# A change to a kernel

A Trainium2 kernel in raw Bass. Each change is traced through the code before it is run; then its result is given, and at the end why.

## The inputs

From the reference program:

~~~python
D_MODEL = 2048
BATCH = 1
SEQ = 256
DEPTH = 2
MIX_WIDTH = D_MODEL
SWA_WIDTH = MIX_WIDTH // 2
DN_WIDTH = MIX_WIDTH - SWA_WIDTH
HEAD_DIM = 64
N_Q_HEADS = SWA_WIDTH // HEAD_DIM
KV_GROUP = 8
N_KV_HEADS = N_Q_HEADS // KV_GROUP
WINDOW = 128
BLOCK = 128
ROPE_THETA = 10000.0
DN_HEAD_DIM = 128
DN_HEADS = DN_WIDTH // DN_HEAD_DIM
CONV_WIDTH = 4
CHUNK = 64
N_EXPERTS = 16
N_GROUPS = 4
EXPERTS_PER_GROUP = N_EXPERTS // N_GROUPS
TOP_K = 2
D_EXPERT = D_MODEL // 4
ALPHA = (2 * DEPTH) ** 0.25
BETA_INIT = (8 * DEPTH) ** -0.25
LN_EPS = 1e-5
RMS_EPS = 1e-6
SWA_KV_DIM = N_KV_HEADS * HEAD_DIM
DN_QKV_DIM = 3 * DN_WIDTH
PROJ_SIZES = (SWA_WIDTH, SWA_KV_DIM, SWA_KV_DIM, DN_QKV_DIM, DN_WIDTH, DN_HEADS, DN_HEADS)
PROJ_DIM = sum(PROJ_SIZES)
kernel_name = "hymba_swa_sink_gdn_grouped_moe_deepnorm"
_drawn_inputs = setup_inputs
def setup_inputs(seed: int = 0) -> dict:
    key = jax.random.key(seed)
    ks = jax.random.split(key, 20)
    f32 = jnp.float32
    def nrm(k, shape, scale):
        return jax.random.normal(k, shape, f32) * scale
    x = nrm(ks[0], (BATCH, SEQ, D_MODEL), 1.0)
    positions = jnp.broadcast_to(jnp.arange(SEQ, dtype=jnp.int32), (BATCH, SEQ))
    w_in = nrm(ks[1], (DEPTH, D_MODEL, PROJ_DIM), D_MODEL ** -0.5)
    attn_sinks = nrm(ks[2], (DEPTH, N_Q_HEADS), 0.5)
    conv_w = nrm(ks[3], (DEPTH, CONV_WIDTH, DN_QKV_DIM), CONV_WIDTH ** -0.5)
    a_log = jnp.log(jax.random.uniform(ks[4], (DEPTH, DN_HEADS), f32, 1.0, 16.0))
    dt = jnp.exp(jax.random.uniform(ks[5], (DEPTH, DN_HEADS), f32, math.log(1e-3), math.log(1e-1)))
    dt_bias = dt + jnp.log(-jnp.expm1(-dt))
    dn_norm_w = 1.0 + nrm(ks[6], (DEPTH, DN_HEAD_DIM), 0.02)
    w_out = nrm(ks[7], (DEPTH, MIX_WIDTH, D_MODEL), MIX_WIDTH ** -0.5 * BETA_INIT)
    ln1_g = 1.0 + nrm(ks[8], (DEPTH, D_MODEL), 0.02)
    ln1_b = nrm(ks[9], (DEPTH, D_MODEL), 0.02)
    router_w = nrm(ks[10], (D_MODEL, N_EXPERTS), D_MODEL ** -0.5)
    router_bias = nrm(ks[11], (N_EXPERTS,), 0.01)
    w_gate = nrm(ks[12], (DEPTH, N_EXPERTS, D_MODEL, D_EXPERT), D_MODEL ** -0.5)
    w_up = nrm(ks[13], (DEPTH, N_EXPERTS, D_MODEL, D_EXPERT), D_MODEL ** -0.5)
    w_down = nrm(ks[14], (DEPTH, N_EXPERTS, D_EXPERT, D_MODEL), D_EXPERT ** -0.5 * BETA_INIT)
    ln2_g = 1.0 + nrm(ks[15], (DEPTH, D_MODEL), 0.02)
    ln2_b = nrm(ks[16], (DEPTH, D_MODEL), 0.02)
    return {"x": x, "positions": positions, "w_in": w_in, "attn_sinks": attn_sinks,
            "conv_w": conv_w, "a_log": a_log, "dt_bias": dt_bias, "dn_norm_w": dn_norm_w,
            "w_out": w_out, "ln1_g": ln1_g, "ln1_b": ln1_b, "router_w": router_w,
            "router_bias": router_bias, "w_gate": w_gate, "w_up": w_up, "w_down": w_down,
            "ln2_g": ln2_g, "ln2_b": ln2_b}
def setup_inputs(seed=0):
    import zlib
    import numpy as np
    out = dict(_drawn_inputs(seed))
    spreads = {}
    factors = {'attn_sinks': 4.108, 'dn_norm_w': 3.969}
    for name, (base, spread) in spreads.items():
        noise = np.random.default_rng([zlib.crc32(name.encode()), seed]).standard_normal(out[name].shape)
        drawn = base * np.exp(spread * noise) if base else spread * noise
        out[name] = jnp.asarray(drawn.astype(out[name].dtype))
    for name, factor in factors.items():
        out[name] = (out[name] * factor).astype(out[name].dtype)
    return out
~~~

## The kernel

This version passes the check below. Parts that the changes do not touch are left out, as marked.

~~~python
from contextlib import ExitStack
import numpy as np
import concourse.bass as bass
from concourse import mybir
F32 = mybir.dt.float32
F32R = mybir.dt.float32r
I32 = mybir.dt.int32
ACT = mybir.ActivationFunctionType
ALU = mybir.AluOpType
AX = mybir.AxisListType
P = 128
WINDOW = 128
# ... lines 13 to 17 left out
SLOTS = 64
# ... lines 19 to 22 left out
        self.sem, self.per = sem, per
    def at(self, turn, n):
        return turn * self.per + n
class Steps:
    def __init__(self, eng, counted, turn):
        self.eng, self.counted, self.turn, self.n = eng, counted, turn, 0
    def do(self, ins):
        self.n += 1
        return ins.then_inc(self.counted.sem, 1)
    def sync(self):
        self.eng.wait_ge(self.counted.sem, self.counted.at(self.turn, self.n))
    def link(self, ins):
        self.do(ins)
        self.sync()
    def close(self):
        if self.counted.per != self.n:
            raise ValueError(f"{self.counted.sem.name} takes {self.n} steps a turn, not {self.counted.per}")
# ... lines 40 to 44 left out
def trunk(nc, x_in, positions, w_in, attn_sinks, conv_w, a_log, dt_bias, dn_norm_w, w_out, ln1_g, ln1_b,
          router_w, router_bias, w_gate, w_up, w_down, ln2_g, ln2_b, out):
    depth, D, proj_dim = w_in.shape
    T = x_in.shape[1]
    NT = T // P
    KC = D // P
# ... lines 51 to 57 left out
    n_exp = router_w.shape[1]
    F = w_gate.shape[3]
    FC = F // P
    EPG = n_exp // N_GROUPS
    EXTRA = 2 * T // SLOTS
    TURNS = n_exp + EXTRA
# ... lines 64 to 66 left out
    PANEL = 512
    PIECE = 4 * PANEL
# ... lines 69 to 77 left out
    N_IN = len(IN_PANELS)
    N_OUT = D // PANEL
    MIX_PIECES = 4 * (N_IN - 1 + N_OUT)
# ... lines 81 to 86 left out
    ORDER += [(i, j) for j in (2, 3) for i in (N_IN, N_IN + 1)]
    ORDER += [(i, j) for i in (N_IN + 2, N_IN + 3) for j in range(4)]
    assert len(ORDER) == MIX_PIECES
# ... lines 90 to 97 stand in the diff
    PAIR_OF_BANKS.update({i: (0, 1) if i % 2 else (2, 3) for i in range(3, 9)})
    FAST_BANKS = {1: (1, 2, 3, 6), 2: (0, 1, 2, 3), 9: (0, 1, 2, 3), 13: (2, 3, 0, 1)}
    PRODUCTS = [("P1", 0, 0), ("P2", 1, 0), ("P6", 1, 1), ("P5", 2, 0), ("P7", 2, 1), ("P4", 3, 1), ("P3", 3, 0)]
    FIRST_IN_BANK = ("P1", "P2", "P5", "P4")
    EXP_SLOTS = 12
    PAIR_PIECES = 24
    EXTRA_SLOTS, FIRST = 3, 4
    LEAD = EXP_SLOTS + EXTRA_SLOTS
    LEAD_SLOTS = list(range(1, EXP_SLOTS + EXTRA_SLOTS)) + [0]
    FIRST_ONCE = (12, 13, 14, 15)
    LEAD_ORDER = [g for g in range(2 * PAIR_PIECES) if g not in FIRST_ONCE]
    LEAD_HOME = {g: LEAD_SLOTS[i % LEAD] for i, g in enumerate(LEAD_ORDER)}
# ... lines 110 to 116 stand in the diff
    N_FLAGS = 3 * n_exp
    AB_AT, TAPS_AT, COLS_AT = T, T + 64, T + 64 + 12 * n_dn
    assert COLS_AT + 2 * depth * KC <= PANEL
    ctx = ExitStack()
    with ctx:
        def sb(name, shape, dt=F32):
            return ctx.enter_context(nc.sbuf_tensor(name, shape, dt))
        def signal(name, per):
            return Signal(ctx.enter_context(nc.semaphore(name)), per)
        ring = sb("ring", [P, RING + 2, PIECE])
        x_nat = sb("x_nat", [P, NT, D])
# ... lines 128 to 135 left out
        acc = mix_acc[:, :].rearrange("p (t d) -> p t d", t=NT)
# ... lines 137 to 150 left out
        hid_t = region_a[:, 2 * PANEL:3 * PANEL].rearrange("p (f s) -> p f s", f=FC)
        y_hi = nc.alloc_sbuf_tensor_at("y_hi", [P, D], F32R, offset=region_a_at + 4 * 1792)
# ... lines 153 to 155 left out
        scat = scat_rows[:, :].rearrange("p (t c) -> p t c", t=NT)
# ... lines 157 to 177 left out
        ln_par = region_cd[:, 0:2 * D].rearrange("p (g d) -> p g d", g=2)
# ... lines 179 to 209 left out
        ident = sb("ident", [P, P])
# ... lines 211 to 220 left out
        before = sb("before", [P, EPG, EPG])
# ... lines 222 to 258 left out
        mean_var = sb("mean_var", [P, NT, 2])
        ln2_cols = sb("ln2_cols", [P, 2, depth, KC])
        ln2_rows = region_b[0:2 * depth * KC, 0:P]
        ln_s = sb("ln_s", [P, 3, NT])
# ... lines 263 to 271 left out
        hot_e = route_tmp[:, 2 * EXTRA * N_FLAGS:].rearrange("p (j e) -> p j e", j=EXTRA)
        ext = sb("ext", [P, 3, EXTRA])
        slot_of = sb("slot_of", [P, NT, TURNS + 2])
        gate_of = sb("gate_of", [P, NT, TURNS + 2])
        pairs_f = sb("pairs_f", [P, 1])
        pairs = sb("pairs", [P, depth + 1], I32)
# ... lines 278 to 284 stand in the diff
        rout_loaded = signal("rout_loaded", 0)
        x_loaded = [signal(f"x_loaded{t}", 0) for t in range(NT)]
# ... lines 287 to 291 left out
        ring_free = signal("ring_free", 0)
        landed = [signal(f"landed{i}", 0) for i in range(EXP_SLOTS)]
# ... lines 294 to 374 left out
        shift_ready = signal("shift_ready", 2)
        cols_loaded = signal("cols_loaded", 0)
        cols_read = signal("cols_read", 0)
        final_steps = signal("final_steps", 0)
        final_ready = signal("final_ready", 0)
        final_norm = signal("final_norm", 0)
# ... lines 381 to 390 left out
        route_ready = signal("route_ready", 1)
        route_seen = signal("route_seen", 1)
# ... lines 393 to 399 stand in the diff
        gateup_done = signal("gateup_done", 2)
        scat_put = signal("scat_put", 8)
        scat_added = signal("scat_added", 8)
        scat_ready = signal("scat_ready", 1)
# ... lines 404 to 407 left out
        down_done = signal("down_done", 4)
        hi_ready = signal("hi_ready", 4)
        y_ready = signal("y_ready", 4)
        stored = signal("stored", 0)
# ... lines 412 to 415 left out
        w_down_v = w_down.rearrange("l e (f p) d -> (l e) p f d", p=P)
# ... lines 417 to 423 left out
        exp_slot = [x_t[:, 0:PIECE]] + [region_b[:, n * PIECE:(n + 1) * PIECE] for n in range(3)] + [conv_sq[:, :]]
# ... lines 425 to 431 left out
        def lead_before(g):
            home = LEAD_HOME[g] if g < 2 * PAIR_PIECES else g % EXP_SLOTS
# ... lines 434 to 436 left out
        def _(pool):
            s = Steps(pool, pool_steps, 0)
            def select(ap, op, fill, base, pattern):
                s.link(pool.affine_select(out=ap, in_=ap, compare_op=op, fill=fill, base=base,
# ... lines 441 to 446 stand in the diff
                s.do(pool.memset(inv_freq[:, i:i + 1], float(f)))
            s.sync()
            select(ident[:, :], ALU.not_equal, 1.0, 0, [[-1, P]])
# ... lines 450 to 511 left out
            def combine(l, f, j):
# ... lines 513 to 519 left out
                pool.tensor_tensor(t1, b12, b11, ALU.subtract).then_inc(combined_ready.sem, 1)
                pool.wait_ge(combined_ready.sem, combined_ready.at(l, 4 * m + 1))
                pool.tensor_tensor(t2, b22, t1, ALU.subtract).then_inc(combined_ready.sem, 1)
                pool.tensor_tensor(b12, b22, b12, ALU.subtract).then_inc(combined_ready.sem, 1)
                pool.wait_ge(combined_ready.sem, combined_ready.at(l, 4 * m + 2))
                pool.tensor_tensor(t4, b21, t2, ALU.subtract).then_inc(combined_ready.sem, 1)
            for l in range(depth):
                for f in range(2, N_FAST):
# ... lines 528 to 536 stand in the diff
                pool.tensor_tensor(part, part, b, ALU.add).then_inc(final_added.sem, 1)
        @block.sync
        def _(sp):
# ... lines 540 to 544 left out
            for t in range(NT):
                sp.dma_start(x_nat[:, t, :], x_in[0, t * P:(t + 1) * P, :]).then_inc(x_loaded[t].sem, 16)
                for j in (2 * t, 2 * t + 1):
                    load_kv(0, j)
            for w, a in enumerate((ln2_g, ln2_b)):
                sp.dma_start(ln2_rows[w * depth * KC:(w + 1) * depth * KC, :], a.rearrange("l (k p) -> (l k) p", p=P))\
                    .then_inc(cols_loaded.sem, 16)
            sp.wait_ge(consts.sem, 1)
            def load(n, counted, src):
# ... lines 554 to 571 stand in the diff
                for n in (8, 9):
                    sp.wait_ge(ring_free.sem, counted + (EXP_SLOTS + 52 - 55))
                    expert_piece(n, experts, lead_home(n))
                for n in range(4, 7):
                    sp.wait_ge(ring_free.sem, counted + (n + 6))
                    expert_piece(n, experts, lead_home(n))
# ... lines 578 to 584 left out
                for n in (10, 18):
                    expert_piece(n, experts, lead_home(n))
            def lead_piece(g, counted, ended, l):
                pair, n = g // PAIR_PIECES, g % PAIR_PIECES
                user = lead_before(g)[-1]
                user_pair, user_n = user // PAIR_PIECES, user % PAIR_PIECES
# ... lines 591 to 618 stand in the diff
                    if i < N_IN:
                        c0 = IN_PANELS[i][1]
                        load(n, first, w_in_v[bass.ds(l, 1), :, 4 * j:4 * j + 4, c0:c0 + PANEL]
# ... lines 622 to 626 left out
                    if (i, j) == (1, 3):
# ... lines 628 to 637 left out
                        for dst, src in ((sinks, attn_sinks), (a_log_b, a_log), (dt_b, dt_bias), (dn_w, dn_norm_w)):
                            sp.dma_start(dst[:, :], row(src)).then_inc(small_loaded.sem, 16)
# ... lines 640 to 649 left out
                first_e = first + (MIX_PIECES - 1)
                first_pair(first_e, (l * n_exp, l * n_exp + 1), l)
                for g in range(LEAD + FIRST, 3 * PAIR_PIECES):
                    if g < 2 * PAIR_PIECES + EXP_SLOTS:
                        lead_piece(g, first_e, pairs0, l)
                    else:
# ... lines 656 to 690 stand in the diff
            def transposes(g, src, dst):
                for j in range(4):
                    last = pe.transpose(dst[:, j * P:(j + 1) * P], src(j), ident[:, :])
                return last
# ... lines 695 to 697 left out
            def turn_x(g, rnd, dst):
                t, c = g // 4, 4 * (g % 4)
                transposes(g, lambda j: x_nat[:, t, (c + j) * P:(c + j + 1) * P], dst).then_inc(xt_done.sem, 1)
            for l in range(depth):
                pairs0 = pairs1 if l else 0
                def arrived(n):
# ... lines 704 to 710 left out
                def settle(m):
                    if owed[0]:
                        m.then_inc(ring_free.sem, owed[0])
# ... lines 714 to 729 left out
                def k_step(i, k, tiles=(0, 1)):
# ... lines 731 to 770 left out
                    elif kk == 3 and kind != "kv":
                        m.then_inc(ring_free.sem, 1)
                def fast_unit(i, j, name):
                    f = FAST.index(i)
                    m, n = 4 * f + j, ORDER.index((i, j))
                    src, added, sums = (xT, 2, x_sums) if i < N_IN else (mixT, 4, mix_sums)
# ... lines 777 to 802 left out
                    for a in range(2):
                        mm = pe.matmul(o, lhs[:, a, :], rhs[:, a, :], start=(j == a == 0 and name in FIRST_IN_BANK),
# ... lines 805 to 993 left out
                for half in range(2):
# ... lines 995 to 1033 left out
                    def in_quarters(out_of, lhs_of, rhs_of):
                        for h in range(HALF):
                            for swap in range(2):
                                for t in range(NT):
                                    rows = blocks[(t + swap) % 2]
# ... lines 1039 to 1170 left out
                def scatter(i, pieces=range(8)):
                    for n in pieces:
                        t, c = n // 4, n % 4
                        if n >= 6:
                            pe.wait_ge(scat_added.sem, scat_added.at(i + l, 1 if n == 6 else 5))
                        pe.matmul(bank[SCATTER_BANKS[n]][:, :], scat[:, t, :], y_hi[:, c * PANEL:(c + 1) * PANEL],
                                  start=True, stop=False)
                        pe.matmul(bank[SCATTER_BANKS[n]][:, :], scat[:, t, :], y_lo[:, c * PANEL:(c + 1) * PANEL],
                                  start=False, stop=True).then_inc(scat_put.sem, 1)
                spin(6, 4)
                pe.wait_ge(pick2_ready.sem, pairs0 + (l + 1))
                gather()
# ... lines 1183 to 1200 stand in the diff
                    if l or turn == 2:
                        uses = pe.snap(uses)
                    def weights(n):
                        return lead_home(turn * PAIR_PIECES + n)[0] if turn < 2 else exp_slot[n % EXP_SLOTS]
                    def here(n):
                        if turn == 2:
                            pe.wait_ge(landed[n % EXP_SLOTS].sem, (uses + (n // EXP_SLOTS + 1)) * 16)
                            return
                        g = turn * PAIR_PIECES + n
                        home, use = LEAD_HOME[g], len(lead_before(g)) + 1
                        if home < EXP_SLOTS:
                            pe.wait_ge(landed[home].sem, (uses + use) * 16)
                        else:
                            pe.wait_ge(lead_landed[home].sem, lead_landed[home].at(l, use) * 16)
                    for w in range(2):
                        for j in range(4):
# ... lines 1217 to 1221 left out
                            for kk in range(4):
                                k = 4 * j + kk
                                for e in range(2):
                                    rows = slice(e * SLOTS, (e + 1) * SLOTS)
# ... lines 1226 to 1229 left out
                                    if k == 0 and w == 1 and e == 0:
                                        m.then_inc(ring_free.sem, 2)
                            m.then_inc(*((ring_free.sem, 2) if j < 3 else (gateup_done.sem, 1)))
                    pe.wait_ge(scat_ready.sem, q + (l + 1))
                    for t in range(NT):
                        m = pe.transpose(bank[0][:, t * P:(t + 1) * P], pick2[:, t, :], ident[:, :])
                        if t == 0:
                            m.then_inc(ring_free.sem, 2)
# ... lines 1238 to 1246 left out
                    if not first:
                        scatter(q, [5])
                    for f in range(FC):
                        m = pe.transpose(bank[2][:, f * P:(f + 1) * P], hid_n[:, f * P:(f + 1) * P], ident[:, :])
                    m.then_inc(hidt_done.sem, 1)
# ... lines 1252 to 1279 stand in the diff
                        for home in range(EXP_SLOTS):
                            pe.sem_inc(landed[home].sem, 16 * (4 - LEAD_USES[home]))
                    pe.wait_ge(pick2_ready.sem, q + (l + 2))
                    gather()
                last_pair = pe.value_load(last_pairs[0:1, bass.ds(l, 1)], min_val=n_exp // 2 - 1,
                                          max_val=depth * TURNS // 2)
# ... lines 1286 to 1291 left out
        def _(act):
            act.wait_ge(consts.sem, 1)
            def take_x(layer, t):
                for g in (4 * t, 4 * t + 1):
                    act.wait_ge(xt_done.sem, xt_done.at(layer, g + 1))
                    src = bank[XT_BANKS[0][g]]
# ... lines 1298 to 1300 left out
                    else:
                        for j in range(4):
                            c = g % 4 * 4 + j
                            m = act.activation(xT[:, c, t * P:(t + 1) * P], src[:, j * P:(j + 1) * P], ACT.Identity,
                                               scale=ln2_cols[:, 0, layer - 1, c:c + 1],
                                               bias=ln2_cols[:, 1, layer - 1, c:c + 1])
# ... lines 1307 to 1311 left out
            for l in range(depth):
                s = Steps(act, act_steps, l)
                def read_x(g, rnd, src):
                    t, c = g // 4, 4 * (g % 4)
                    act.wait_ge(xt_done.sem, xt_done.at(l, 8 * rnd + g + 1))
                    act.activation(xT[:, c:c + 4, t * P:(t + 1) * P],
                                   src[:, :].rearrange("p (c t) -> p c t", c=4), ACT.Copy).then_inc(xt_act.sem, 1)
# ... lines 1319 to 1344 left out
                act.activation(gates[:, 1], gates[:, 0], ACT.Exp, scale=-1.0).then_inc(ab_act.sem, 1)
                s.do(act.activation(gates[:, 7, 0], a_log_b[:, :], ACT.Exp))
                act.activation(gates[:, 8], gates[:, 9], ACT.Exp, scale=-1.0).then_inc(ab_act.sem, 1)
# ... lines 1348 to 1457 left out
                act.sem_inc(scat_ready.sem, 1)
                act.sem_inc(y_ready.sem, 4)
                pairs0 = pairs1 if l else 0
# ... lines 1461 to 1468 left out
                def pair_turn(q, last, first=False):
# ... lines 1470 to 1477 left out
                    for e in range(2):
                        rows = slice(e * SLOTS, (e + 1) * SLOTS)
                        act.activation(slot_gate[rows, :], bank[0][rows, NT * P + e:NT * P + e + 1], ACT.Copy)
                    act.activation(scat_rows[:, :], bank[0][:, 0:NT * P], ACT.Copy).then_inc(scat_ready.sem, 1)
# ... lines 1482 to 1487 left out
                    act.wait_ge(scat_ready.sem, q + (l + 2))
                    for n, c in enumerate(DOWN_ORDER):
                        act.wait_ge(down_done.sem, q * 4 + (n + 1))
                        act.activation(y_hi[:, c * PANEL:(c + 1) * PANEL], bank[4 + c][:, :], ACT.Copy,
                                       scale=slot_gate[:, 0:1]).then_inc(hi_ready.sem, 1)
                    if not last:
                        gather_out(q + 1)
                last_pair = act.value_load(last_pairs[0:1, bass.ds(l, 1)], min_val=n_exp // 2 - 1,
                                           max_val=depth * TURNS // 2)
                pair_turn(pairs0, False, first=True)
                with act.Fori(pairs0 + 1, last_pair) as q:
                    pair_turn(act.snap(q * 1), False)
                pair_turn(last_pair, True)
                for t in range(NT):
                    act.wait_ge(var_ready.sem, var_ready.at(l, 2 + t + 1))
# ... lines 1503 to 1516 stand in the diff
                s.close()
        @block.vector
        def _(dve):
            tt, ts, stt = dve.tensor_tensor, dve.tensor_scalar, dve.scalar_tensor_tensor
            dve.sem_inc(ring_free.sem, EXP_SLOTS)
            dve.wait_ge(consts.sem, 1)
            def take_x(layer, g):
                t, c0 = g // 4, 4 * (g % 4)
                dve.wait_ge(xt_done.sem, xt_done.at(layer, g + 1))
                src = bank[XT_BANKS[0][g]]
# ... lines 1527 to 1537 left out
            for l in range(depth):
                s = Steps(dve, dve_steps, l)
                def read_x(g, rnd, src):
                    t, c = g // 4, 4 * (g % 4)
                    dve.wait_ge(xt_done.sem, xt_done.at(l, 8 * rnd + g + 1))
                    dve.tensor_copy(xT[:, c:c + 4, t * P:(t + 1) * P],
                                    src[:, :].rearrange("p (c t) -> p c t", c=4)).then_inc(xt_dve.sem, 1)
                def add_sums(src, sums, lo, hi):
# ... lines 1546 to 1552 left out
                    tt(s4, a12, s2, ALU.subtract).then_inc(sums_ready.sem, 1)
# ... lines 1554 to 1570 left out
                def rope(ps, t, heads, out_ap):
# ... lines 1572 to 1575 left out
                    src = ps.rearrange("p (h d) -> p h d", h=2 * heads)
# ... lines 1577 to 1583 left out
                def combine(f, j):
# ... lines 1585 to 1591 left out
                    tt(t1, b12, b11, ALU.subtract).then_inc(combined_ready.sem, 1)
                    dve.wait_ge(combined_ready.sem, combined_ready.at(l, 4 * m + 1))
                    tt(t2, b22, t1, ALU.subtract).then_inc(combined_ready.sem, 1)
                    tt(b12, b22, b12, ALU.subtract).then_inc(combined_ready.sem, 1)
                    dve.wait_ge(combined_ready.sem, combined_ready.at(l, 4 * m + 2))
                    tt(t4, b21, t2, ALU.subtract).then_inc(combined_ready.sem, 1)
# ... lines 1598 to 1603 left out
                if l == 0:
# ... lines 1605 to 1611 left out
                    for j, shift in ((1, 0.0), (2, 0.25)):
                        once.link(ts(ang[:, 3], ang[:, 0], 1.0 / (2.0 * np.pi), shift, ALU.mult, ALU.add))
                        once.link(ts(ang[:, 3], ang[:, 3], big, -big, ALU.add, ALU.add))
                        src = ang[:, 0]
                        for part in parts:
                            once.link(stt(out=ang[:, j], in0=ang[:, 3], scalar=-part, in1=src, op0=ALU.mult, op1=ALU.add))
                            src = ang[:, j]
# ... lines 1619 to 1886 left out
                def spread_of(n, t):
                    s.sync()
                    s.do(dve.memset(ln_s[:, :, t], 0.0))
                    dve.bn_aggr(mean_var[:, t, :], stats[:, t, :, :]).then_inc(var_ready.sem, 1)
                    dve.wait_ge(var_ready.sem, var_ready.at(l, n + t + 1))
                def layer_norm(t):
# ... lines 1893 to 1898 left out
                    for g in range(4):
                        cols = slice(g * D // 4, (g + 1) * D // 4)
                        part = slice(g * KC // 4, (g + 1) * KC // 4)
# ... lines 1902 to 1992 left out
                s.do(ts(last_pairs[:, bass.ds(l, 1)], ext[:, 2, 0:1], -1.0, None, ALU.add))
                s.link(dve.tensor_copy(pairs[:, bass.ds(l + 1, 1)], ext[:, 2, 0:1]))
                dve.sem_inc(moe_open.sem, 1)
                s.link(tt(hot[:, :, :], bc(cum[:, side, :], 1, EXTRA), bc(extra_id[:, :], 2, N_FLAGS), ALU.is_equal))
                s.link(tt(hot[:, :, :], hot[:, :, :], bc(flags[:, :], 1, EXTRA), ALU.mult))
                s.link(tt(hot_w[:, :, :], hot[:, :, :], bc(flag_exp[:, :], 1, EXTRA), ALU.mult))
# ... lines 1999 to 2005 stand in the diff
                    h1 = hot_w[:, :, 0:n_exp]
                    s.link(tt(h1, hot_e[:, :, :], bc(slot1[:, t, :], 1, EXTRA), ALU.mult))
                    s.link(dve.tensor_reduce(slot_of[:, t, n_exp:TURNS], h1, AX.X, ALU.add))
                    s.link(tt(h1, hot_e[:, :, :], bc(gate[:, t, :], 1, EXTRA), ALU.mult))
                    s.link(dve.tensor_reduce(gate_of[:, t, n_exp:TURNS], h1, AX.X, ALU.add))
# ... lines 2011 to 2013 left out
                pairs0 = pairs1 if l else 0
                pairs1 = dve.value_load(pairs[0:1, bass.ds(l + 1, 1)], min_val=n_exp // 2, max_val=depth * TURNS // 2)
                last_of = dve.value_load(pair_n[0:1, 0:1], min_val=n_exp // 2 - 1, max_val=TURNS // 2 - 1)
                def add_scattered(i, pieces=range(8)):
                    for n in pieces:
                        t, c = n // 4, n % 4
                        dve.wait_ge(scat_put.sem, scat_put.at(i + l, n + 1))
                        a = acc[:, t, c * PANEL:(c + 1) * PANEL]
                        tt(a, bank[SCATTER_BANKS[n]][:, :], a, ALU.add).then_inc(scat_added.sem, 1)
                def column_stats(m, tiles=(0, 1)):
# ... lines 2024 to 2029 stand in the diff
                    dve.wait_ge(silu_ready.sem, q + 1)
                    tt(hid_n, bank[3][:, :], act_n, ALU.mult).then_inc(hid_ready.sem, 1)
                    if first:
                        dve.wait_ge(scat_put.sem, scat_put.at(q + l, 8))
                        dve.sem_inc(scat_added.sem, 8)
# ... lines 2035 to 2037 left out
                    for n, c in enumerate(DOWN_ORDER):
                        dve.wait_ge(hi_ready.sem, q * 4 + (n + 1))
                        cols = slice(c * PANEL, (c + 1) * PANEL)
                        stt(out=y_lo[:, cols], in0=bank[4 + c][:, :], scalar=slot_gate[:, 0:1], in1=y_hi[:, cols],
                            op0=ALU.mult, op1=ALU.subtract).then_inc(y_ready.sem, 1)
# ... lines 2043 to 2046 left out
                with dve.Fori(1, last_of) as pair:
                    pair_turn(pair, dve.snap(pairs0 + pair))
                pair_turn(last_of, dve.snap(pairs0 + last_of), last=True)
                dve.wait_ge(cols_read.sem, 1)
                def shift(t):
                    dve.wait_ge(ln_sqrt.sem, ln_sqrt.at(l, 2 + t + 1))
# ... lines 2053 to 2068 stand in the diff
                if l == depth - 1:
                    dve.wait_ge(affine_loaded.sem, affine_loaded.at(depth - 1, 32))
                    scaled(0)
                    shift(0)
                    column_stats(3, (1,))
                    spread_of(2, 1)
                    scaled(1)
                    shift(1)
# ... lines 2077 to 2085 stand in the diff
                column_stats(3, (1,))
                shift(0)
                spread_of(2, 1)
                dve.sem_inc(scat_added.sem, 8)
# ... lines 2090 to 2112 left out
~~~

## The check

Each version is built for the chip and then run in the instruction-level simulator with its race detector on. The run must end, and the outputs must be finite and agree with the reference within bounds. A version can fail by a data race, a semaphore race, a deadlock, NaN or inf, wrong values, a read of memory that it has not written, or a refusal by the build. The simulator fills memory that was never written with NaN and refuses most reads of bytes that still belong to an earlier tile. The race detector takes semaphore waits and drains, with what follows from them, as order. Queue order serves between TensorE's matmuls and transposes, except in the row-tile case below; on another engine it does not order a compute instruction's write after an earlier compute instruction's read, whatever the distance. It also counts as data races, when nothing orders them, two engines on one PSUM bank and 32-partition quadrant, reads included; two matmuls from different row tiles of one tiling mode into one bank and quadrant; and two Pool instructions in which different Q7 cores both read or both write the same 16 partitions, the cores being counted from each operand's start partition. A wait on an engine's compute instruction covers its earlier compute instructions. Most reads of SBUF or PSUM bytes last written under another tensor's name are refused, padding included.

## Change 1, to the kernel above

~~~diff
--- before.py
+++ after.py
@@ -90,8 +90,8 @@
     SCATTER_BANKS = [4, 5, 6, 7, 1, 3, 4, 1]
     GATHER_BANKS = [2, 3, 0, 1]
     DOWN_ORDER = [1, 2, 3, 0]
-    POOL_FINAL = [(0, 2), (0, 3), (1, 3)]
-    DVE_FINAL = [(0, 0), (0, 1), (1, 0), (1, 1), (1, 2)]
+    POOL_FINAL = [(0, 1024, 1536), (0, 1536, 2048), (1, 1792, 2048)]
+    DVE_FINAL = [(0, 0, 512), (0, 512, 1024), (1, 0, 512), (1, 512, 1024), (1, 1024, 1536), (1, 1536, 1792)]
     NORM_BANKS = [4, 6, 7, 5]
     XT_BANKS = [[0, 1, 2, 3, 4, 5, 6, 7], [0, 1, 6, 7, 2, 3, 0, 1]]
     PAIR_OF_BANKS = {0: (0, 4), 10: (0, 1), 11: (2, 3), 12: (0, 1), 14: (2, 3)}
@@ -110,7 +110,7 @@
     LEAD_HOME.update({g: LEAD + i for i, g in enumerate(FIRST_ONCE)})
     LEAD_USES = [sum(home == s for home in LEAD_HOME.values()) for s in range(LEAD)]
     assert all(uses == 3 for uses in LEAD_USES[1:]) and LEAD_USES[0] == 2
-    PAIR_COUNTED = 16
+    PAIR_COUNTED = PAIR_PIECES - 2
     assert MIX_PIECES % RING == 0 and PAIR_PIECES == 2 * EXP_SLOTS
     MIX_USES = MIX_PIECES // RING
     LEVELS = P.bit_length() - 1
@@ -278,7 +278,7 @@
         last_pairs = sb("last_pairs", [P, depth], I32)
         pair_n = sb("pair_n", [P, 1], I32)
         extra_n = sb("extra_n", [P, depth], I32)
-        extra_e = sb("extra_e", [P, EXTRA], I32)
+        extra_e = sb("extra_e", [P, EXTRA + 2], I32)
         bank = [ctx.enter_context(nc.psum_tensor(f"bank{i}", [P, PANEL], F32)) for i in range(8)]
         consts = signal("consts", 0)
         pool_steps = signal("pool_steps", 0)
@@ -393,7 +393,7 @@
         open_seen = signal("open_seen", 1)
         moe_open = signal("moe_open", 1)
         act_steps = signal("act_steps", 5)
-        dve_steps = signal("dve_steps", 373)
+        dve_steps = signal("dve_steps", 379)
         gather_done = signal("gather_done", 4)
         gather_read = signal("gather_read", 4)
         pick2_ready = signal("pick2_ready", 1)
@@ -441,6 +441,8 @@
                                           pattern=pattern, channel_multiplier=1))
             s.do(pool.memset(ident[:, :], 0.0))
             s.do(pool.memset(pairs[:, :], 0))
+            for i in range(2):
+                s.do(pool.memset(extra_e[:, i:i + 1], n_exp - 2 + i))
             s.do(pool.memset(w_rout[:, :, :], 0.0))
             for i in range(HEAD_DIM // 2):
                 f = np.float32(1.0) / np.power(np.float32(ROPE_THETA), np.float32(2 * i / HEAD_DIM))
@@ -528,9 +530,9 @@
                     for j in range(4):
                         combine(l, f, j)
             pool.wait_ge(affine_loaded.sem, affine_loaded.at(depth - 1, 32))
-            for i, (t, c) in enumerate(POOL_FINAL):
-                part = x_nat[:, t, c * PANEL:(c + 1) * PANEL]
-                g, b = (ln_par[:, w, c * PANEL:(c + 1) * PANEL] for w in range(2))
+            for i, (t, lo, hi) in enumerate(POOL_FINAL):
+                part = x_nat[:, t, lo:hi]
+                g, b = (ln_par[:, w, lo:hi] for w in range(2))
                 pool.wait_ge(final_norm.sem, i + 1)
                 pool.tensor_tensor(part, part, g, ALU.mult).then_inc(final_pool.sem, 1)
                 pool.wait_ge(final_pool.sem, i + 1)
@@ -554,18 +556,20 @@
                 if n >= RING:
                     sp.wait_ge(ring_free.sem, counted + (EXP_SLOTS + n + 1 - RING))
                 elif l:
-                    sp.wait_ge(down_done.sem, before0 * 4 + ((n + 1) // 2 + 1))
+                    sp.wait_ge(ring_free.sem, counted + (n + 8))
                 sp.dma_start(piece(n), src).then_inc(mix_landed[n % RING].sem, 16)
-            def expert_piece(n, experts, home):
+            def expert_piece(n, experts, home, by_column=False):
                 le = experts[n % 2]
                 if n < 16:
                     w = (w_gate_v, w_up_v)[n // 8]
                     src = w[bass.ds(le, 1), :, n % 8 // 2, :].rearrange("a p f -> (a p) f")
                 else:
+                    f = (n - 16) // 2
+                    src = w_down_v[bass.ds(le, 1), :, f, :].rearrange("a p d -> (a p) d")
+                dst, arrived = home
+                if n >= 16 and by_column:
                     c = DOWN_ORDER[(n - 16) // 2]
                     src = w_down_v[bass.ds(le, 1), :, :, c * PANEL:(c + 1) * PANEL].rearrange("a p f d -> (a p) f d")
-                dst, arrived = home
-                if n >= 16:
                     dst = dst.rearrange("p (f d) -> p f d", f=FC)
                 sp.dma_start(dst, src).then_inc(arrived.sem, 16)
             def first_pair(counted, experts, l):
@@ -591,28 +595,26 @@
                 if user_n < PAIR_COUNTED:
                     sp.wait_ge(ring_free.sem, counted + (EXP_SLOTS + user_pair * PAIR_COUNTED + user_n + 1))
                 else:
-                    sp.wait_ge(down_done.sem, ended * 4 + (user_pair * 4 + (user_n - 16) // 2 + 1))
+                    sp.wait_ge(down_done.sem, ended * 4 + (user_pair + 1) * 4)
                 home = lead_home(g) if pair < 2 else (exp_slot[n % EXP_SLOTS], landed[n % EXP_SLOTS])
                 expert_piece(n, (l * n_exp + 2 * pair, l * n_exp + 2 * pair + 1), home)
-            def expert_pair(counted, ended, experts):
+            def expert_pair(counted, ended, experts, by_column=False):
                 for n in range(PAIR_PIECES):
                     if n >= EXP_SLOTS:
                         sp.wait_ge(ring_free.sem, counted + (n + 1))
-                    elif n < 4:
+                    elif n < EXP_SLOTS - 2:
                         sp.wait_ge(ring_free.sem, counted + (n + 1 + PAIR_PIECES - PAIR_COUNTED))
                     else:
-                        sp.wait_ge(down_done.sem, ended * 4 + ((n - 4) // 2 + 1))
-                    expert_piece(n, experts, (exp_slot[n % EXP_SLOTS], landed[n % EXP_SLOTS]))
+                        sp.wait_ge(down_done.sem, ended * 4 + 4)
+                    expert_piece(n, experts, (exp_slot[n % EXP_SLOTS], landed[n % EXP_SLOTS]), by_column)
             for l in range(depth):
                 pairs0 = sp.value_load(pairs[0:1, bass.ds(l, 1)], min_val=l * n_exp // 2,
                                        max_val=depth * TURNS // 2) if l else 0
-                before0 = sp.value_load(last_pairs[0:1, bass.ds(l - 1, 1)], min_val=l * n_exp // 2 - 1,
-                                        max_val=depth * TURNS // 2) if l else 0
                 first = sp.snap(l * (MIX_PIECES - 1) + pairs0 * PAIR_COUNTED) if l else 0
                 def row(a):
                     return a[bass.ds(l, 1)].rearrange("a n -> (a n)").partition_broadcast(P)
                 if l:
-                    sp.wait_ge(ring_free.sem, first + EXP_SLOTS)
+                    sp.wait_ge(ring_free.sem, first + (EXP_SLOTS - 6))
                     for j in range(4):
                         load_kv(l, j)
                 for n, (i, j) in enumerate(ORDER):
@@ -656,35 +658,35 @@
                         n = g % PAIR_PIECES
                         sp.wait_ge(ring_free.sem, first_e + (2 * PAIR_COUNTED + n + 1))
                         expert_piece(n, (l * n_exp + 4, l * n_exp + 5), (exp_slot[n - EXP_SLOTS], landed[n - EXP_SLOTS]))
-                with sp.Fori(0, n_exp // 2 - 3) as e:
+                with sp.Fori(0, n_exp // 2 - 4) as e:
                     expert_pair(first_e + 3 * PAIR_COUNTED + e * PAIR_COUNTED, pairs0 + 2 + e,
                                 (l * n_exp + 6 + e * 2, l * n_exp + 7 + e * 2))
                 sp.wait_ge(route_ready.sem, l + 1)
                 sp.sem_inc(route_seen.sem, 1)
                 more = sp.value_load(extra_n[0:1, bass.ds(l, 1)], min_val=0, max_val=EXTRA // 2)
+                def listed(j):
+                    return [l * n_exp + sp.value_load(extra_e[0:1, bass.ds(j * 2 + i, 1)], min_val=0, max_val=n_exp - 1)
+                            for i in range(2)]
                 with sp.If(more > 0):
                     with sp.Fori(0, more) as j:
-                        e0 = sp.value_load(extra_e[0:1, bass.ds(j * 2, 1)], min_val=0, max_val=n_exp - 1)
-                        e1 = sp.value_load(extra_e[0:1, bass.ds(j * 2 + 1, 1)], min_val=0, max_val=n_exp - 1)
-                        expert_pair(first_e + (n_exp // 2 + j) * PAIR_COUNTED, pairs0 + (n_exp // 2 - 1 + j),
-                                    (l * n_exp + e0, l * n_exp + e1))
+                        expert_pair(first_e + (n_exp // 2 - 1 + j) * PAIR_COUNTED, pairs0 + (n_exp // 2 - 2 + j), listed(j))
+                expert_pair(first_e + (n_exp // 2 - 1 + more) * PAIR_COUNTED, pairs0 + (n_exp // 2 - 2 + more),
+                            listed(more), by_column=True)
                 sp.wait_ge(down_done.sem, pairs0 * 4 + 8)
                 sp.dma_start(ln_par[:, 0, :], row(ln2_g)).then_inc(affine_loaded.sem, 16)
                 sp.dma_start(ln_par[:, 1, :], row(ln2_b)).then_inc(affine_loaded.sem, 16)
-            def store(t, c, n):
-                cols = slice(c * PANEL, (c + n) * PANEL)
-                sp.dma_start(out[0, t * P:(t + 1) * P, cols], x_nat[:, t, cols]).then_inc(stored.sem, 16)
+            def store(t, lo, hi):
+                sp.dma_start(out[0, t * P:(t + 1) * P, lo:hi], x_nat[:, t, lo:hi]).then_inc(stored.sem, 16)
             sp.wait_ge(final_ready.sem, 2)
-            store(0, 0, 2)
+            store(0, 0, 1024)
             sp.wait_ge(final_added.sem, 2)
-            store(0, 2, 2)
+            store(0, 1024, 2048)
             sp.wait_ge(final_ready.sem, 4)
-            store(1, 0, 2)
-            sp.wait_ge(final_ready.sem, 5)
-            store(1, 2, 1)
+            store(1, 0, 1024)
+            sp.wait_ge(final_ready.sem, 6)
             sp.wait_ge(final_added.sem, 3)
-            store(1, 3, 1)
-            sp.wait_ge(stored.sem, 16 * 5)
+            store(1, 1024, 2048)
+            sp.wait_ge(stored.sem, 16 * 4)
         @block.tensor
         def _(pe):
             pe.wait_ge(consts.sem, 1)
@@ -1183,18 +1185,40 @@
                 pe.wait_ge(moe_open.sem, l + 1)
                 pairs1 = pe.value_load(pairs[0:1, bass.ds(l + 1, 1)], min_val=n_exp // 2, max_val=depth * TURNS // 2)
                 def residual(t, c):
-                    pe.matmul(bank[4 * t + c][:, :], ident[:, :], acc[:, t, c * PANEL:(c + 1) * PANEL],
-                              start=True, stop=False)
+                    return pe.matmul(bank[4 * t + c][:, :], ident[:, :], acc[:, t, c * PANEL:(c + 1) * PANEL],
+                                     start=True, stop=False)
                 def column_out(q, m):
                     c = DOWN_ORDER[m]
                     cols = slice(c * PANEL, (c + 1) * PANEL)
                     pe.wait_ge(y_ready.sem, (q + (l + 1)) * 4 + (m + 1))
                     for t in range(NT):
-                        if t:
+                        if t and m == 3:
                             residual(1, c)
-                        pe.matmul(bank[4 * t + c][:, :], scat[:, t, :], y_hi[:, cols], start=False, stop=False)
+                        hi = pe.matmul(bank[4 * t + c][:, :], scat[:, t, :], y_hi[:, cols], start=m < 3, stop=False)
+                        if t == 0 and m < 2:
+                            hi.then_inc(ring_free.sem, 2)
                         pe.matmul(bank[4 * t + c][:, :], scat[:, t, :], y_lo[:, cols], start=False, stop=True)\
                             .then_inc(scat_put.sem, 1)
+                def down_by_column(q, here, weights):
+                    for m, c in enumerate(DOWN_ORDER):
+                        n = 16 + 2 * m
+                        if m == 1:
+                            pe.wait_ge(scat_ready.sem, q + (l + 2))
+                            pe.wait_ge(scat_added.sem, scat_added.at(q + l, 8))
+                            residual(0, DOWN_ORDER[3]).then_inc(ring_free.sem, 2)
+                        here(n)
+                        here(n + 1)
+                        pe.wait_ge(scat_added.sem, scat_added.at(q + l, c + 1 if c else 7))
+                        for f in range(FC):
+                            for e in range(2):
+                                rows = slice(e * SLOTS, (e + 1) * SLOTS)
+                                mm = pe.matmul(bank[4 + c][rows, :], hid_t[:, f, rows],
+                                               weights(n + e)[:, f * PANEL:(f + 1) * PANEL],
+                                               start=(f == 0), stop=(f == FC - 1))
+                        mm.then_inc(down_done.sem, 1)
+                        if m:
+                            column_out(q, m - 1)
+                    column_out(q, 3)
                 def pair_turn(q, turn=2, last=False):
                     first = turn == 0
                     uses = q * 2 if turn == 2 else pairs0 * 2
@@ -1252,28 +1276,25 @@
                     if not first:
                         scatter(q, [6, 7])
                     pe.wait_ge(hidt_read.sem, q + 1)
-                    for m, c in enumerate(DOWN_ORDER):
-                        n = 16 + 2 * m
-                        if last and m == 1:
-                            pe.wait_ge(scat_ready.sem, q + (l + 2))
-                            pe.wait_ge(scat_added.sem, scat_added.at(q + l, 8))
-                            for cc in range(4):
-                                residual(0, cc)
+                    if last:
+                        down_by_column(q, here, weights)
+                        return
+                    for f in range(FC):
+                        n = 16 + 2 * f
                         here(n)
                         here(n + 1)
-                        pe.wait_ge(scat_added.sem, scat_added.at(q + l, c + 1 if c else 7))
-                        for f in range(FC):
+                        for c in DOWN_ORDER:
+                            if f == 0:
+                                pe.wait_ge(scat_added.sem, scat_added.at(q + l, c + 1 if c else 7))
                             for e in range(2):
                                 rows = slice(e * SLOTS, (e + 1) * SLOTS)
-                                mm = pe.matmul(bank[4 + c][rows, :], hid_t[:, f, rows],
-                                               weights(n + e)[:, f * PANEL:(f + 1) * PANEL],
-                                               start=(f == 0), stop=(f == FC - 1))
-                        mm.then_inc(down_done.sem, 1)
-                        if last and m:
-                            column_out(q, m - 1)
-                    if last:
-                        column_out(q, 3)
-                        return
+                                m = pe.matmul(bank[4 + c][rows, :], hid_t[:, f, rows],
+                                              weights(n + e)[:, c * PANEL:(c + 1) * PANEL],
+                                              start=(f == 0), stop=(f == FC - 1))
+                            if f == FC - 1:
+                                m.then_inc(down_done.sem, 1)
+                        if f < FC - 1:
+                            m.then_inc(ring_free.sem, 2)
                     pe.wait_ge(scat_ready.sem, q + (l + 2))
                     pe.wait_ge(scat_added.sem, scat_added.at(q + l, 8))
                     if turn == 1:
@@ -1503,14 +1524,17 @@
                     act.activation(ln_s[:, 0, t:t + 1], mean_var[:, t, 1:2], ACT.Sqrt, bias=eps_dn[:, 2:3])\
                         .then_inc(ln_sqrt.sem, 1)
                     act.wait_ge(shift_ready.sem, shift_ready.at(l, t + 1))
+                    if l == depth - 1:
+                        for tile, lo, hi in POOL_FINAL:
+                            if tile == t:
+                                c = lo // PANEL
+                                act.activation(x_nat[:, t, lo:hi], bank[4 * t + c][:, lo % PANEL:(hi - 1) % PANEL + 1], ACT.Identity,
+                                               scale=ln_s[:, 1, t:t + 1], bias=ln_s[:, 2, t:t + 1]).then_inc(final_norm.sem, 1)
+                        continue
                     for c in range(4):
-                        if l == depth - 1 and (t, c) not in POOL_FINAL:
-                            continue
                         m = act.activation(x_nat[:, t, c * PANEL:(c + 1) * PANEL], bank[4 * t + c][:, :], ACT.Identity,
                                            scale=ln_s[:, 1, t:t + 1], bias=ln_s[:, 2, t:t + 1])
-                        if l == depth - 1:
-                            m.then_inc(final_norm.sem, 1)
-                        elif c % 2:
+                        if c % 2:
                             m.then_inc(layer_open.sem, 1)
                     if l + 1 < depth:
                         take_x(l + 1, t)
@@ -1999,7 +2023,7 @@
                 s.link(dve.tensor_reduce(ext[:, 0, :], hot_w[:, :, :], AX.X, ALU.add))
                 s.link(tt(hot_w[:, :, :], hot[:, :, :], bc(flag_off[:, :], 1, EXTRA), ALU.mult))
                 s.link(dve.tensor_reduce(ext[:, 1, :], hot_w[:, :, :], AX.X, ALU.add))
-                s.do(dve.tensor_copy(extra_e[:, :], ext[:, 0, :]))
+                s.do(dve.tensor_copy(extra_e[:, 2:], ext[:, 0, :]))
                 s.link(tt(hot_e[:, :, :], hot[:, :, 0:n_exp], hot[:, :, n_exp:2 * n_exp], ALU.add))
                 s.link(tt(hot_e[:, :, :], hot_e[:, :, :], hot[:, :, 2 * n_exp:3 * n_exp], ALU.add))
                 for t in range(NT):
@@ -2024,6 +2048,8 @@
                     for t in tiles:
                         c = DOWN_ORDER[m]
                         dve.wait_ge(scat_put.sem, scat_put.at(pairs1 + l, 2 * m + t + 1))
+                        if m < 3:
+                            s.link(tt(bank[4 * t + c][:, :], bank[4 * t + c][:, :], acc[:, t, c * PANEL:(c + 1) * PANEL], ALU.add))
                         s.do(dve.bn_stats(stats[:, t, c, :], bank[4 * t + c][:, :]))
                 def pair_turn(pair, q, first=False, last=False):
                     dve.wait_ge(gateup_done.sem, q * 2 + 2)
@@ -2053,16 +2079,18 @@
                     s.link(dve.reciprocal(ln_s[:, 1, t:t + 1], ln_s[:, 0, t:t + 1]))
                     ts(ln_s[:, 2, t:t + 1], mean_var[:, t, 0:1], ln_s[:, 1, t:t + 1], -1.0, ALU.mult, ALU.mult)\
                         .then_inc(shift_ready.sem, 1)
+                def final_part(i):
+                    t, lo, hi = DVE_FINAL[i]
+                    c = lo // PANEL
+                    return t, slice(lo, hi), bank[4 * t + c][:, lo % PANEL:(hi - 1) % PANEL + 1]
                 def scaled(i):
-                    t, c = DVE_FINAL[i]
-                    stt(out=bank[4 * t + c][:, :], in0=bank[4 * t + c][:, :], scalar=mean_var[:, t, 0:1],
-                        in1=ln_par[:, 0, c * PANEL:(c + 1) * PANEL], op0=ALU.subtract, op1=ALU.mult)\
+                    t, cols, v = final_part(i)
+                    stt(out=v, in0=v, scalar=mean_var[:, t, 0:1], in1=ln_par[:, 0, cols], op0=ALU.subtract, op1=ALU.mult)\
                         .then_inc(final_steps.sem, 1)
                 def shifted(i):
-                    t, c = DVE_FINAL[i]
-                    cols = slice(c * PANEL, (c + 1) * PANEL)
+                    t, cols, v = final_part(i)
                     dve.wait_ge(final_steps.sem, i + 1)
-                    stt(out=x_nat[:, t, cols], in0=bank[4 * t + c][:, :], scalar=ln_s[:, 1, t:t + 1],
+                    stt(out=x_nat[:, t, cols], in0=v, scalar=ln_s[:, 1, t:t + 1],
                         in1=ln_par[:, 1, cols], op0=ALU.mult, op1=ALU.add).then_inc(final_ready.sem, 1)
                 column_stats(3, (0,))
                 spread_of(2, 0)
@@ -2077,9 +2105,9 @@
                     s.sync()
                     for i in (0, 1):
                         shifted(i)
-                    for i in (2, 3, 4):
+                    for i in range(2, len(DVE_FINAL)):
                         scaled(i)
-                    for i in (2, 3, 4):
+                    for i in range(2, len(DVE_FINAL)):
                         shifted(i)
                     s.close()
                     continue
~~~

### Trace

1. The diff, hunk by hunk.
   - `POOL_FINAL`/`DVE_FINAL` become column ranges, and tile 1 columns 1536..2048 are split at 1792.
   - `PAIR_COUNTED` goes from 16 to 22.
   - `extra_e` gains two columns. `dve_steps` goes from 373 to 379.
   - Pool memsets `extra_e[:, 0:2]` to 14 and 15. The Pool final loop takes ranges.
   - SP: next-layer mix loads wait on `ring_free`. Down pieces are cut by f, or by column in the last pair. The waits of `lead_piece` and `expert_pair` change.
   - SP: `before0` is gone, the last expert pair is listed through `extra_e`, and there are four stores.
   - PE: `residual` returns its matmul, `column_out` uses start flags, `down_by_column` is new, and the ordinary down loop runs f outermost.
   - ACT: the last layer reads only the ranges of `POOL_FINAL`.
   - DVE: `extra_e[:, 2:]` is written, `column_stats` adds `acc`, and the final parts go by range.

2. Does PE give 22 `ring_free` counts per pair? For w=0, j=0..2 gives 6. The `k == 0 and w == 1` matmul gives 2, w=1 gives 6 and the t=0 pick transpose gives 2, which makes 16. The f loop adds 2 for each of f=0,1,2, so 22. In the last pair, `residual(0, DOWN_ORDER[3])` gives 2 and `column_out` with m=0 and m=1 gives 2 each, again 22. The count agrees.

3. Does `expert_pair` wait for the right users? The previous pair starts at absolute value counted - 10.
   - Piece n < 10 reuses the slot of piece n+12, free at counted - 10 + n + 13 = counted + n + 3, which is the printed wait.
   - Pieces 10 and 11 reuse 22 and 23, and wait for four `down_done` increments.
   - For n ≥ 12, 12 + counted + (n - 11) = counted + n + 1, as printed.
   - In `lead_piece`, g=48 follows g=33 in slot 0 and g=59 follows g=44 (user_n 20), both counted. Users 22 and 23 go to `down_done`.
   
   These waits close.

4. Pair numbering with n_exp = 16: `Fori(0, 4)` covers pairs 3..6 with experts 6..13. `listed(0)` gives 14, 15 as pair 7. With more = 0 it is the by-column call at first_e + 7*22 and ended pairs0 + 6, so seven pairs are done. With more = 4 the highest index is 9, inside `EXTRA + 2` = 10. Columns 0 and 1 come from the Pool memsets and the rest from `extra_e[:, 2:]` before `route_ready`. PE uses turn index 7 for the same experts. No fault here.

5. Next-layer mix loads. The new wait first + n + 8 is count 18+n inside the last pair.
   - n=0: count 18 comes from `residual`, issued after the m=0 column. The TensorE page says that matmuls complete in program order, so piece 17 is read.
   - n=1..3 need at most 21, supplied after columns m=1 and m=2.
   - n=4 and n=5 need first+13 and first+14, that is, one and two releases of the new layer.
   
   Could PE need piece 4 before releasing piece 0? The first entries of `ORDER` and the release lines are left out. Nothing printed shows such a cycle. The kv wait first + 6 equals count 16 of the last pair, as formerly.

6. PSUM in the down loops. The f-outer loop keeps four groups open in banks 5, 6, 7, 4, each in its own bank. The two e halves use partitions 0..63 and 64..127, so quadrants are separate and `start=(f == 0)` clears each once. The Trainium skill's page "PSUM — Partial Sum Buffer" allows groups in different quadrants of one bank. Each bank's previous read is covered by `scat_added` at f=0: counts 2, 3, 4 and 7. At f=3 each column carries `down_done`, and no matmul has two increments.

7. `column_out`: for m=0..2, `start=m < 3` opens banks 1, 2, 3 and 5, 6, 7. `y_ready` m+1 orders the reads of 4+c before. Banks 1..3 were last read before `scat_added` 8 and `hidt_read`. For m=3, bank 0 is seeded at m=1 after `scat_ready`, and bank 4 is seeded by `residual(1, c)`. The later matmuls there accumulate. Sums are right.

8. The new DVE add `tt(bank, bank, acc, ALU.add)` has one PSUM and one SBUF input and an fp32 PSUM output, so it is legal. Are the earlier `acc` writes complete? The `scat_put` wait follows PE's wait on all 8 `scat_added`, so yes. `s.link` orders the add before `bn_stats`. Six links, m=0..2 by two tiles, give 373 + 6 = 379.

9. Final ranges. DVE_FINAL[5] = (1, 1536, 1792): `lo // PANEL` = 3, bank 4*1+3 = 7, columns 0..256. POOL_FINAL[2] = (1, 1792, 2048): bank 7 too, columns 1792 % 512 = 256 to 512. Before the change, bank 7 was wholly ACT's and banks 4, 5, 6 DVE's. Now two engines touch bank 7 on all 128 partitions. What orders them?

10. ACT, for t=1: `act.wait_ge(shift_ready.sem, shift_ready.at(l, t + 1))`, then the `ACT.Identity` activation reading bank 7, columns 256..512, with `final_norm` on completion. That wait orders it only after `shift(1)`. DVE after `shift(1)`: `s.sync()`, `shifted(0)`, `shifted(1)`, `scaled(2)`..`scaled(5)`, `shifted(2)`..`shifted(5)`. `scaled(5)` reads and writes bank 7, columns 0..256; `shifted(5)` reads it. Their waits are on `dve_steps` and `final_steps` i+1, both raised by DVE. `final_norm` is waited on by Pool alone, and Pool's results go to `final_pool` and `final_added`, which this DVE code never waits for. The `ln_sqrt` wait in `shift(1)` precedes ACT's read and does not cover it.

11. Do disjoint columns save it? The PSUM page says that ScalarE and VectorE on one bank and 32-partition quadrant collide even at disjoint columns, reads included. The stated check counts this as a data race. No wait leads from the ACT read to `scaled(5)`, or from `shifted(5)` to the ACT read, so the pair is unordered on every schedule.

12. Stores: the (1, 1024, 2048) store waits for `final_ready` 6 and `final_added` 3, covering both halves. Four stores match `16 * 4`. Count, slot and value checks close. The unseen release order in step 5 is only a possible deadlock, while the bank 7 conflict follows from printed lines. The forecast is a data race in the last layer's final normalisation, between ACT's read of bank 7 and DVE's `scaled(5)`/`shifted(5)`.

Verdict before the run: it fails with a data race (chance of passing: 5 in 100).

### Result

The version failed with a data race.

~~~text
PsumBankConflict: PSUM bank conflict (core 0): DVE READ(bank7) and the earlier Activation READ(bank7) both use PSUM bank 7, partitions 0-31, and nothing orders them: the earlier instruction is Activation instruction #501 and engine DVE is only synchronized with Activation instructions through #500.
Prior Instruction I-9361 : ACT Activation wait:S[shift_ready]>=4 out=[dt.float32@x_nat_set+3840:[[4096, 128], [1, 256]]] in=[dt.float32@bank7_set+256:[[512, 128], [1, 256]], dt.float32@ln_s_set+5:[[6, 128], [1, 1]], dt.float32@ln_s_set+3:[[6, 128], [1, 1]], 0] func=ActivationFunctionType.Identity  update:S[final_norm]++1
Current Instruction I-11853 : DVE TensorScalarPtr out=[dt.float32@bank7_set:[[512, 128], [1, 256]]] in=[dt.float32@bank7_set:[[512, 128], [1, 256]], dt.float32@mean_var_set+2:[[4, 128], [1, 1]], dt.float32@region_cd_set+1536:[[4096, 128], [1, 256]]] op0=AluOpType.subtract reverse0=False op1=AluOpType.mult reverse1=False apply_transpose=False is_tensor_scalar_addr=False is_scalar_tensor_tensor=True is_tensor_tensor_scan=False negate_second_output=False  update:S[final_steps]++1
~~~

## Trying a fix

Steps 9 to 11 found it. `final_norm`++ marks Activation #501, reading bank 7 from column 256; the DVE instruction is `scaled(5)` on columns 0 to 255, synchronized only through #500. `scaled(5)` needs a wait for `final_norm` 3, which also covers `shifted(5)`.

~~~diff
--- before.py
+++ after.py
@@ -2086,4 +2086,6 @@
                 def scaled(i):
                     t, cols, v = final_part(i)
+                    if i == len(DVE_FINAL) - 1:
+                        dve.wait_ge(final_norm.sem, len(POOL_FINAL))
                     stt(out=v, in0=v, scalar=mean_var[:, t, 0:1], in1=ln_par[:, 0, cols], op0=ALU.subtract, op1=ALU.mult)\
                         .then_inc(final_steps.sem, 1)
~~~

ACT raises `final_norm` three times, the third on completing its bank 7 read, so `scaled(5)` and the later `shifted(5)` follow that read. ACT needs only `shift_ready` 4 there, raised by `shift(1)` before DVE waits, so no cycle arises. No step count changes, as a wait adds none. The ranges and the 1792 split stay. The remaining risk is a later fault near the stores, which looks small because their counts of 4, 6 and 3 agree. Chance of passing: 89 in 100.

The patched version passed the check.

The run confirms that the added wait closes the conflict and that no further fault shows in the simulator; the patched version was not run on a chip. The patch cures the fault, since ACT's read now completes before `scaled(5)`, DVE's first access to bank 7 after `shift(1)`. It gives up the overlap of that read with `scaled(5)`, and `shifted(2)` to `shifted(5)` queue behind the wait as well. The printed final ranges share no other bank between ACT and DVE.

## Why change 1 failed

The deciding rule is the one on the Trainium skill's page "PSUM — Partial Sum Buffer", which the stated check also applies: two engines on one bank and quadrant need a wait between them, for disjoint columns and for two reads alike. Before the change, `POOL_FINAL` and `DVE_FINAL` named whole panels, so in the final normalisation each bank was used by only one of the two engines; DVE's statistics on bank 7 were finished before `shift_ready` let ACT in.

On a chip, overlap in time would raise `PSUM_COLLISION` and can spoil the data read; whether these two overlap is not run.

The trace in hindsight. The forecast was right, and by the true cause; steps 9 to 11 decided it. The recounts hold: 22 releases per pair, six new links for 379, index 7 for the listed pair of experts 14 and 15, and `final_ready` 6 with `final_added` 3 before the last store. Step 5 left a possible deadlock open because the first entries of `ORDER` and the release lines are left out; the patched version keeps those waits and ended its run, so that doubt is settled for the simulator. Step 7's bank histories rest partly on left-out lines, and the pass supports them.

To carry over. When work on a PSUM tile is re-divided by column range between two engines, map each range to its bank and its 32-partition quadrants, and require a wait between the engines for every bank and quadrant that both touch, even where their columns are disjoint and both only read.
